# A change to a kernel

A Trainium2 kernel in raw Bass. Each change is traced through the code before it is run; then its result is given, and at the end why.

## The inputs

From the reference program:

~~~python
D_MODEL = 2048
BATCH = 1
SEQ = 256
DEPTH = 1
D_MIX = D_MODEL
D_RWKV = D_MIX // 2
RWKV_HEAD = 64
RWKV_HEADS = D_RWKV // RWKV_HEAD
D_POOL = D_MIX - D_RWKV
POOL_WINDOWS = (2, 4, 8, 16)
N_POOL_GROUPS = len(POOL_WINDOWS)
POOL_GROUP = D_POOL // N_POOL_GROUPS
DECAY_LORA = max(32, int(round(1.8 * D_RWKV ** 0.5 / 32)) * 32)
AAA_LORA = max(32, int(round(1.8 * D_RWKV ** 0.5 / 32)) * 32)
GATE_LORA = max(32, int(round(0.6 * D_RWKV ** 0.8 / 32)) * 32)
RWKV_SPLITS = (D_RWKV, 2 * D_RWKV, 3 * D_RWKV, 3 * D_RWKV + DECAY_LORA, 3 * D_RWKV + DECAY_LORA + AAA_LORA)
N_RWKV_COLS = 3 * D_RWKV + DECAY_LORA + AAA_LORA + GATE_LORA
D_IN = N_RWKV_COLS + D_POOL
D_FF = ((8 * D_MODEL // 3 + 255) // 256) * 256
CONV_WIDTH = 3
N_MOD = 6
RMS_EPS = 1e-6
GN_EPS = 64e-5
L2_EPS = 1e-12
D_CONV = D_MODEL // 2
N_HEADS = 16
N_KV_HEADS = 4
HEAD_DIM = 64
D_ATTN = N_HEADS * HEAD_DIM
D_KV = N_KV_HEADS * HEAD_DIM
WINDOW = 128
BLOCK = 128
ROPE_THETA = 10000.0
EPS = 1e-6
def setup_inputs(seed=0):
    out = dict(first_inputs(seed))
    for name, value in second_inputs(seed + 1).items():
        if name != "x":
            out[name + "_2"] = value
    return out
def setup_inputs(seed=0):
    import zlib
    import numpy as np
    out = dict(_drawn_inputs(seed))
    spreads = {}
    factors = {'a0': 3.887,
     'ln_x_w': 3.633,
     'ln_x_b': 8.0,
     'pool_b': 8.0,
     'conv_b': 7.147,
     'norm_mix_g_2': 2.962,
     'b_gate_2': 8.0,
     'sink_logits_2': 64.0,
     'norm_ffn_g_2': 14.03,
     'ffn_conv_b_2': 13.757,
     'norm_final_g_2': 7.875}
    for name, (base, spread) in spreads.items():
        noise = np.random.default_rng([zlib.crc32(name.encode()), seed]).standard_normal(out[name].shape)
        drawn = base * np.exp(spread * noise) if base else spread * noise
        out[name] = jnp.asarray(drawn.astype(out[name].dtype))
    for name, factor in factors.items():
        out[name] = (out[name] * factor).astype(out[name].dtype)
    return out
~~~

## The kernel

This version passes the check below. Parts that the changes do not touch are left out, as marked.

~~~python
from contextlib import ExitStack
import concourse.bass as bass
from concourse import mybir
ALU = mybir.AluOpType
ACT = mybir.ActivationFunctionType
AX = mybir.AxisListType
F32 = mybir.dt.float32
F32R = mybir.dt.float32r
P = 128
T = 256
DM = 2048
KT = DM // P
HEAD = 64
# ... lines 14 to 20 left out
CH = 64
# ... lines 22 to 24 left out
DKT = 15
# ... lines 26 to 92 left out
C_RES = {"ident": 0, "ones": 128, "headones": 256, "eps": 384, "rms_eps": 384, "gn_eps": 385}
# ... lines 94 to 103 left out
def quarters(s, n, part):
    if s == SEGMENTS - 1:
        return [2 * n + part] if n < SEG_HALVES else []
    first = n + n // 2
    return [first] if part == 0 else [first + 1] if n % 2 else []
# ... lines 109 to 132 left out
def blocks_program(nc, stream, x_in, param_in, lora_in, pool_w_in, pool_inv_in, res_in, wkv_in, att_in, out):
    with ExitStack() as ctx:
# ... lines 135 to 161 left out
        def layout(at=0):
# ... lines 163 to 189 left out
        zmat = rec("zmat", [P, 8, CH])
# ... lines 191 to 195 left out
        state = rec("state", [P, 2, 2, HEAD])
        faded = wssq[:, 0:2 * HEAD].rearrange("p (a n) -> p a n", a=2)
# ... lines 198 to 200 left out
        t2 = rec("t2", [P, 2, T])
# ... lines 202 to 228 left out
        row_norm, twice_norm, key_cols, group_cols = small[:, 26:28], small[:, 28:30], small[:, 0:8], small[:, 8:16]
        head_pair = res[:, 256:384].rearrange("p (h d) -> p h d", h=2)[:, :, 0]
        ident = res[:, 0:128]
# ... lines 232 to 240 left out
        bank = [ctx.enter_context(nc.psum_tensor(f"bank{n}", [P, 512], F32)) for n in range(4)]
        banks4 = ctx.enter_context(nc.psum_tensor("banks4", [P, 4, 512], F32))
        bank += [banks4[:, n] for n in range(4)]
        aux, ada = bank[2], bank[3]
        rstd, rstd_twice = aux[:, T:2 * T], ada[:, T:2 * T]
# ... lines 246 to 262 left out
        kk_cols, kk_wide, kk_scaled = sem("kk_cols"), sem("kk_wide"), sem("kk_scaled")
        gn_cols, gn_wide = sem("gn_cols"), sem("gn_wide")
# ... lines 265 to 272 left out
        inverse_ready = sem("inverse_ready")
        from_state, from_state_out, r_mm, r_ready, u_mm, u_ready = sem("from_state"), sem("from_state_out"), sem("r_mm"), sem("r_ready"), sem("u_mm"), sem("u_ready")
        s_mm, s_ready, y_mm, y_ready = sem("s_mm"), sem("s_ready"), sem("y_mm"), sem("y_ready")
        var_in, var_sum, gn_std, gn_out, mixed = (
            sem("var_in"), sem("var_sum"), sem("gn_std"), sem("gn_out"), sem("mixed"))
        pool_z, pool_mm, pool_out = sem("pool_z"), sem("pool_mm"), sem("pool_out")
        rot_mm, roped, vt_mm, vt_ready = sem("rot_mm"), sem("roped"), sem("vt_mm"), sem("vt_ready")
        score_mm, masked, shifted, expd, divided = sem("score_mm"), sem("masked"), sem("shifted"), sem("expd"), sem("divided")
        av_mm, av_ready = sem("av_mm"), sem("av_ready")
        kk_half, kk_raw, normed_y, convolved = sem("kk_half"), sem("kk_raw"), sem("normed_y"), sem("convolved")
        yahi_ready, ya_ready, merged, small_out = sem("yahi_ready"), sem("ya_ready"), sem("merged"), sem("small_out")
        pt_mm, pt_ready, o_mm, oahi_ready, oa_ready = sem("pt_mm"), sem("pt_ready"), sem("o_mm"), sem("oahi_ready"), sem("oa_ready")
        def tile_bank(t):
            if isinstance(t, tuple):
                return bank[((0, 1, 3, 7) if t[0] == "wout" else (4, 5, 6, 7))[t[1]]][:, :]
            for phase in ("up1", "up2"):
                n = t - FIRST_TILE[phase]
                if 0 <= n < TILES[phase]:
                    return bank[(0, 1, 4, 5)[n % 4]][:, :]
            n = t - FIRST_TILE["wout"]
            if 0 <= n < TILES["wout"]:
                return bank[(0, 1, 3, 7)[n % 4]][:, :]
            n = t - FIRST_TILE["ao"]
            if 0 <= n < TILES["ao"] and n % 4 < 2:
                return bank[(3, 7)[n % 4]][:, :]
            return bank[t % 2][:, :]
        def large_half(t):
            return tile_bank(t)[:, 0:T]
        def small_half(t):
            return tile_bank(t)[:, T:2 * T]
        def pcol(name, n, count=1):
            return par[:, bass.ds(PCOL[name] + n, count)] if not isinstance(n, int) else par[:, PCOL[name] + n:PCOL[name] + n + count]
        def one(t, n):
            if isinstance(n, int):
                return t[:, n]
            return t[:, bass.ds(n, 1)].rearrange("p o n -> p (o n)")
        def col(t, n):
            return t[:, n:n + 1] if isinstance(n, int) else t[:, bass.ds(n, 1)]
        def flat(t):
            return t.rearrange("p a b -> p (a b)")
        def half(e):
# ... lines 314 to 319 stand in the diff
            return t[:, n:n + 2] if isinstance(n, int) else t[:, bass.ds(n, 2)]
        FILLS = ["h1", "mixed", "h2", "u1", "gmix", "u2"]
        SUMS = ["x0", "x1", "x2", "x4", "x5"]
        READ_BEFORE = {"h1": 0, "mixed": 2 * (FIRST_CHUNK["wout"]), "h2": 2 * FIRST_CHUNK["up1"]}
        def make_chain(eng, counter):
            now = {"n": 0, "i": 0, "per": 0, "due": 0}
            def link(ins):
                now["n"] += 1
                ins.then_inc(counter, 1)
                eng.wait_ge(counter, now["n"] + now["per"] * now["i"])
            def enter(i, start, per):
                now["due"] = now["n"] + per
                now["n"] -= per * start
                now["i"], now["per"] = i, per
            def leave(start, times):
                per = now["per"]
                now["n"] += per * start
                assert now["n"] == now["due"], f"{now['n'] - now['due']} links more in the loop's body than said"
                now["n"] += per * (times - 1)
                now["i"], now["per"] = 0, 0
            return link, enter, leave
        block = ctx.enter_context(nc.Block())
        @block.sync
        def _(sp):
            sp.dma_start(par[:], param_in).then_inc(par_loaded, 16)
            sp.dma_start(res[:], res_in).then_inc(res_loaded, 16)
            def load(r):
                static, i, per = r
                dst = raw[:, static % RING].rearrange("p k n -> p (k n)")
                if isinstance(i, int):
                    src = stream[source(static + per * i)]
                else:
                    src = stream[bass.ds(per * i + source(static), 1)].rearrange("o p n -> p (o n)")
                sp.dma_start(dst, src).then_inc(raw_full[static % RING], 16)
            def load_four(phase):
                for n in range(4):
                    r = PLACE[FIRST_CHUNK[phase]] + n
                    freed(r - RING)
                    first, kt = RAW[0] if phase == "lora" else source(r - n), FOUR_ORDER[phase][4 * n]
                    src = stream[first:first + 4, :, kt * P:(kt + 4) * P].rearrange("j p n -> p j n")
                    dst = raw[:, r % RING].rearrange("p (j k) n -> p j (k n)", j=4)
# ... lines 361 to 399 left out
        def _(pe):
# ... lines 401 to 404 left out
            def blocks_product(k, t, blocks, pair, starts, stops, ready=None):
                for n, (b, kt) in enumerate(blocks):
# ... lines 407 to 410 left out
                    nc.tensor.matmul(tile_bank(t), wh, flat(pair[:, kt]), start=starts and n == 0, stop=False)
# ... lines 412 to 441 left out
            def ada_chunk(r, n):
# ... lines 443 to 447 left out
                for g in range(4):
                    mm = nc.tensor.matmul(ada[32 * g:32 * g + 32, :], crep[:, kt], src[:, 512 * g:512 * g + 512],
                                          start=kt == 0, stop=kt == KT - 1, tile_position=(0, 32 * g))
                mm.then_inc(ada_used, 1)
            def ada_turn(n):
                pe.wait_ge(ada_copied, n + 1)
                for b in range(4):
                    mm = nc.tensor.transpose(aux[:, b * P:(b + 1) * P], ada_row[:, b * P:(b + 1) * P], ident)
                mm.then_inc(ada_turned, 1)
            def stat(name):
# ... lines 458 to 470 left out
                token_sums(aux, ((ssq, one_col), (ft[:, 1], one_col))).then_inc(stat_ready, 1)
            def spread(dst, cols, signal):
                for b in range(2):
                    mm = nc.tensor.transpose(dst[:, b * P:(b + 1) * P], cols[:, b:b + 1].to_broadcast([P, P]), ident)
# ... lines 475 to 495 left out
            def lora_decay(j):
                if j >= 2:
                    pe.wait_ge(lora_out, 4 * (j - 2) + 4)
                for p in range(2):
                    for c in range(2):
                        d = (2 * j + p) * P + 64 * c
                        for w in range(2):
                            mm = nc.tensor.matmul(work[2 * (j % 2) + w][half(c), p * T:(p + 1) * T], lora_w[half(w), 0, d:d + 64],
                                                  lora_x[half(w), 0], start=True, stop=True, tile_position=(64 * w, 64 * c))
# ... lines 505 to 514 left out
            def hold(signal, value):
                pe.wait_ge(signal, value)
                pe.sem_inc(pe_held, 1)
            def products_step(g):
                hold(prep_done, g + 1)
                for j in range(4):
                    p, hh = j // 2, j % 2
                    for w in range(2):
                        for q in range(2):
                            rows, m = half(q), 4 * q + j
                            for e in range(2):
                                c = 2 * hh + e
                                dst = work[m // 2][half(e), (m % 2) * 256 + w * 128:(m % 2) * 256 + w * 128 + 128]
                                mm = nc.tensor.matmul(dst, bk[rows, p, w, c * CH:(c + 1) * CH],
                                                      ar[rows, p, c].rearrange("p a t -> p (a t)"), start=True, stop=True,
                                                      tile_position=(64 * q, 64 * e))
                            if hh == 1 and w == 1:
                                mm.then_inc(products, 1)
            def turn_step(g):
                pe.wait_ge(products_masked, 4 * g + 4)
                hold(token_shifted, LORA_CHUNKS + 6 + 6 * g)
                for n in range(12):
                    ph, w = n // 3, n % 3
                    p, hh = ph // 2, ph % 2
                    cols = slice(hh * P, hh * P + P)
                    dst = work[n // 4][:, (n % 4) * P:(n % 4 + 1) * P]
                    if w == 2:
                        mm = nc.tensor.matmul(dst, vraw[:, p, cols], centring[:], start=True, stop=True)
                    else:
                        mm = nc.tensor.transpose(dst, bk[:, p, w, cols], ident)
                    if n % 4 == 3:
                        mm.then_inc(turned, 1)
            def pairs(level, order):
                for ks in order:
                    for j in range(2):
                        for k in ks:
                            for e in range(2):
                                yield 2 * k + j, k, e, half_of(k, level, e)
# ... lines 553 to 555 left out
            def z_step(g, level):
                hold(level_ready, 6 * g + level + 1)
                if level == 0:
                    for m in range(8):
                        for e in range(2):
                            mm = nc.tensor.matmul(work[3][half(e), m * CH:(m + 1) * CH], bm[half(e), 0, m], eye[half(e), :],
                                                  start=True, stop=True, tile_position=(64 * e, 64 * e))
                else:
                    hold(level_done, 5 * g + level)
                    if level == 1:
                        hold(tok_ready, 3 * g + 3)
                    for m, k, e, t in pairs(level, PAIRS[level % 2]):
                        dst, cols = level_tile(k, level, m % 2)
                        mm = nc.tensor.matmul(dst[half(t), cols], bm[half(e), level % 2, m], tinvt[half(e), m], start=True,
                                              stop=True, tile_position=(64 * e, 64 * t))
                mm.then_inc(level_z, 1)
            def t_step(g, level):
                hold(level_zs, 5 * g + level)
                if level > 1:
                    hold(inverse_ready, 10 * g + 2 * level - 2)
                if level < 5:
                    for m, k, e, t in pairs(level, PAIRS[level % 2]):
                        dst, cols = level_tile(k, level, m % 2)
                        mm = nc.tensor.matmul(dst[half(e), cols], tinv[half(t), m], zmat[half(t), m], start=True,
                                              stop=True, tile_position=(64 * t, 64 * e))
                    mm.then_inc(level_t, 1)
                for m, k, e, t in pairs(level, ((0, 1), (3, 2))):
                    new = half_of(k, level + 1, e)
                    at = 128 * (k // 2) + CH * (m % 2)
                    mm = nc.tensor.matmul(work[2 if t == new else 3][half(new), at:at + CH], zmat[half(t), m], tinv[half(t), m],
                                          start=True, stop=True, tile_position=(64 * t, 64 * new))
                mm.then_inc(level_t, 1)
            def rows_of(c):
                hh, e = c // 2, c % 2
                return 64 * e, [(4 * q + 2 * p + hh, p, q, 2 * p + hh) for p in range(2) for q in range(2)]
            def av_step(g):
                hold(level_zs, 5 * g + 5)
                for hh in range(2):
                    for q in range(2):
                        for e in range(2):
                            for p in range(2):
                                at = (2 * hh + q) * CH
                                to = half_of(p, 0, e)
                                mm = nc.tensor.matmul(work[e][half(to), at:at + CH], nb[half(e), 4 * q + 2 * p + hh, 2],
                                                      tok[half(e), 2 * p + hh, 2, half(q)], start=True, stop=True,
                                                      tile_position=(64 * e, 64 * to))
                mm.then_inc(av_mm, 1)
            def r_step(g, c):
                hold(s_ready, 3 * g + c)
                for m, p, q, ph in rows_of(c)[1]:
                    to = half_of(p, 0, c % 2)
                    mm = nc.tensor.matmul(work[q][half(to), 256:256 + CH], ar[half(q), p, c, 0], state[half(q), c % 2, p],
                                          start=True, stop=True, tile_position=(64 * q, 64 * to))
                mm.then_inc(r_mm, 1)
                for p in range(2):
                    for q in range(2):
                        at = 2 * CH * c + p * CH
                        mm = nc.tensor.matmul(work[2][half(q), at:at + CH], state[half(q), c % 2, p], ar[half(q), p, c, 1],
                                              start=True, stop=True, tile_position=(64 * q, 64 * q))
                mm.then_inc(from_state, 1)
            def u_step(g, c):
                e = c % 2
                if c == 0:
                    hold(inverse_ready, 10 * g + 10)
                    hold(av_ready, g + 1)
                else:
                    hold(r_ready, 3 * g + c)
                for q in range(2):
                    for p in range(2):
                        at = half_of(p, 0, e)
                        src = av[half(at), 0, 0, q] if c == 0 else rs[half(at), e, q]
# ... lines 627 to 636 stand in the diff
                        cols = slice(64 * q, 64 * q + 64)
# ... lines 638 to 648 stand in the diff
                        for m, _, q, ph in heads[2 * p:2 * p + 2]:
                            rows = slice(64 * q, 64 * q + 64)
                            dst = work[3][rows, p * T + c * CH:p * T + (c + 1) * CH]
                            lhs = tok[e:e + 64, ph, 2, rows] if values is None else values[e:e + 64, 2 * p + q]
# ... lines 653 to 658 stand in the diff
            def head_columns(src):
# ... lines 660 to 671 stand in the diff
                if g == NGROUP - 1:
                    pe.wait_ge(mod_ready, 6)
                else:
                    pe.wait_ge(kk_scaled, g + 2)
# ... lines 676 to 685 stand in the diff
                head_columns(flat(t2[:])).then_inc(kk_sum, 1)
            def bonus_step(i):
                pe.wait_ge(bonus_in, i + 1)
                if i:
                    pe.wait_ge(gn_out, i)
                head_sum(t1).then_inc(bonus_sum, 1)
            def recurrence_step(n, g):
                first = {0: (products_step, ()), 1: (z_step, (0,)), 2: (t_step, (1,)), 3: (t_step, (2,)),
                         4: (t_step, (3,)), 5: (t_step, (4,)), 6: (t_step, (5,)), 7: (u_step, (0,)),
                         8: (r_step, (1,)), 10: (u_step, (2,)), 11: (r_step, (3,)), 13: (var_step, ())}
                then = {1: (z_step, (1,)), 2: (z_step, (2,)), 3: (z_step, (3,)), 4: (z_step, (4,)),
                        5: (z_step, (5,)), 6: (av_step, ()), 8: (u_step, (1,)), 9: (r_step, (2,)), 11: (u_step, (3,))}
                (first if g == NGROUP - 1 else then)[14] = (var_spread, ())
                states = {(7, 1): 0, (9, 0): 1, (10, 1): 2}
                for part, steps in ((0, first), (1, then)):
                    if (n, part) == (1, 0):
                        turn_step(g)
                    if n in steps:
                        step, more = steps[n]
# ... lines 705 to 713 stand in the diff
                k = 2 * FIRST_CHUNK["wkv"] + h
                t = FIRST_TILE["wkv"] + h // 2
                if h % 2 == 0 and q % 2 == 0:
                    tile_wait(t, 0, 0)
                if q % 2 == 0:
                    pe.wait_ge(lo_ready, k + 1)
                blocks = [(b, 8 * (h % 2) + b) for b in range(4 * (q % 2), 4 * (q % 2) + 4)]
                mm = blocks_product(k, t, blocks, act2, q % 4 == 0, q % 4 == 3)
                if q % 2 == 1:
                    mm.then_inc(half_used, 1)
            def opening():
                ada_chunk(ADA_PLACE[0], ADA0)
                for n in range(OPEN_FIRST, 16):
                    full_half("wkv", n, 0, 0, free=n < OPEN_FIRST + 4)
                    for j in LORA_AT.get(n, ()):
                        if j == 0:
                            pe.wait_ge(lora_loaded, 16)
                            pe.wait_ge(lora_act, 1)
                            pe.wait_ge(tile_sum, 4)
                        lora_decay(j)
                    if n == 6:
                        pe.wait_ge(lora_act, 3)
                    if 6 <= n <= 9:
                        lora_gate(n - 6)
                    for a in (1, 2) if n == OPEN_FIRST else (n,):
                        ada_chunk(ADA_PLACE[a], ADA0 + a)
                    if n == 6:
                        kk_step(0)
                    if n == 8:
                        kk_spread(0)
                    if n == 14:
                        bonus_step(0)
            def pool_step(j):
                pe.wait_ge(pool_z, j + 1)
                if j == 0:
                    pe.wait_ge(pool_loaded, 32)
                if j == 3:
                    pe.wait_ge(pool_out, 2)
                for d in range(2):
                    for k in range(2):
                        mm = nc.tensor.matmul(work[j % 3][:, d * T:(d + 1) * T], pool_w[:, j, k, d], mix[:, NR + 2 * j + k],
                                              start=k == 0, stop=k == 1)
                mm.then_inc(pool_mm, 1)
            def segment(s):
                last = s == SEGMENTS - 1
                for n in range(16):
                    steps = recurrence_step(n, s - 1)
                    for part in range(2):
                        for q in quarters(s, n, part):
                            quarter(s, q)
                        if part == 1 and n % 2 == 0 and not last:
                            for a in (n, n + 1):
                                ada_chunk(ADA_PLACE[KT * s + a], ADA0 + KT * s + a)
                        next(steps)
                        if n == 10 and part == 0 and not last:
# ... lines 769 to 822 left out
            for s in range(2):
                for p in range(2):
                    mm = nc.tensor.transpose(work[1][:, s * 256 + p * P:s * 256 + (p + 1) * P],
                                             qkv[:, 10 + p, s * P:(s + 1) * P], ident)
            mm.then_inc(vt_mm, 1)
            branches(1)
            def attend(n, i, kv):
# ... lines 830 to 833 left out
                if n == 1:
# ... lines 835 to 839 left out
                    for b in range(2):
                        for c in range(2):
                            for e in range(2):
                                at = b * P + 64 * c
                                mm = nc.tensor.matmul(work[1 + e][half(c), b * T:(b + 1) * T], qr[half(e), at:at + 64],
                                                      qkv[half(e), 8 + kv], start=True, stop=True, tile_position=(64 * e, 64 * c))
                                if b == 1 and c == 1:
                                    mm.then_inc(score_mm, 1)
                if n == 4:
                    pe.wait_ge(divided, j + 1)
                    for e in range(2):
                        for b in range(2):
                            for s in range(2):
                                mm = nc.tensor.transpose(work[1 + e][:, s * T + b * P:s * T + (b + 1) * P],
                                                         prob[:, e, b, s * P:(s + 1) * P], ident)
# ... lines 855 to 893 left out
        def _(act):
# ... lines 895 to 907 left out
            def std(name):
                act.wait_ge(stat_ready, SUMS.index(name) + 1)
                nc.scalar.activation(row_norm, aux[:, 0:2], ACT.Sqrt, bias=rms_eps, scale=1.0 / DM).then_inc(std_ready, 1)
# ... lines 911 to 936 left out
            nc.scalar.activation(crep[:], par[:, 0:KT].unsqueeze(2).to_broadcast([P, KT, 32]), ACT.Silu).then_inc(crep_ready, 1)
# ... lines 938 to 1000 left out
            def keys_out(g):
                act.wait_ge(av_mm, g + 1)
                nc.scalar.activation(av[:].rearrange("p e h q t -> p e (h q t)"), banks4[:, 0:2, 0:256], ACT.Copy).then_inc(av_ready, 1)
            def state_part(g, c):
                act.wait_ge(from_state, 3 * g + c)
                act.wait_ge(mixed, g)
                nc.scalar.activation(t2[:, :, c * CH:(c + 1) * CH], work[2][:, 2 * CH * c:2 * CH * (c + 1)].rearrange("p (a t) -> p a t", a=2),
                                     ACT.Copy).then_inc(from_state_out, 1)
            def variance_in(g):
                act.wait_ge(y_ready, g + 1)
                nc.scalar.activation(flat(zmat[:]), flat(t2[:]), ACT.Square).then_inc(var_in, 1)
            def group_std(g):
                act.wait_ge(var_sum, g + 1)
                nc.scalar.activation(group_cols, aux[:, 0:8], ACT.Sqrt, bias=gn_eps, scale=1.0 / HEAD).then_inc(gn_std, 1)
            def group_affine(g):
                act.wait_ge(gn_out, 1 + g)
                for p in range(2):
                    nc.scalar.activation(t2[:, p], t2[:, p], ACT.Identity, scale=pcol("ln_w", p + 2 * g), bias=pcol("ln_b", p + 2 * g))\
                        .then_inc(normed_y, 1)
            def decay_out(i):
                act.wait_ge(cumulated, i + 1)
                nc.scalar.activation(flat(ep[:]), flat(en[:]), ACT.Exp, scale=-EXP_HALF).then_inc(decays, 1)
                nc.scalar.activation(flat(ea[:]), flat(ea[:]), ACT.Exp, scale=-EXP_HALF).then_inc(decays, 1)
                act.wait_ge(decays, 2 + 3 * i)
                nc.scalar.activation(flat(en[:]), flat(en[:]), ACT.Exp, scale=EXP_HALF).then_inc(decays, 1)
            def square_keys(i):
                act.wait_ge(kk_raw, i + 1)
                nc.scalar.activation(flat(t2[:]), flat(kk), ACT.Square).then_inc(kk_sq, 1)
            def key_norm(i):
                act.wait_ge(kk_sum, i + 1)
                nc.scalar.activation(key_cols, aux[:, 0:8], ACT.Sqrt).then_inc(kk_norm, 1)
# ... lines 1032 to 1046 left out
            def segment(s):
                g, last = s - 1, s == SEGMENTS - 1
                for n in range(0 if s else OPEN_FIRST, 17):
# ... lines 1050 to 1071 left out
                    if last and n == 1:
                        act.dma_start(pool_w[:].rearrange("p g a b n -> p (g a b n)"), pool_w_in).then_inc(pool_loaded, 16)
                        act.dma_start(flat(pool_inv[:]), pool_inv_in).then_inc(pool_loaded, 16)
# ... lines 1075 to 1212 left out
            nc.scalar.activation(flat(vtok[:]), work[1][:, :], ACT.Copy).then_inc(vt_ready, 1)
            branches(1)
            def attend(n, i, kv):
# ... lines 1216 to 1224 left out
                if n == 4:
                    for e in range(2):
# ... lines 1227 to 1230 left out
                        nc.scalar.activation(flat(pt[:, 2 * e:2 * e + 2]), work[1 + e][:, :], ACT.Copy).then_inc(pt_ready, 1)
# ... lines 1232 to 1271 left out
        def _(dve):
# ... lines 1273 to 1295 left out
            def reciprocal_std(name):
                dve.wait_ge(std_ready, SUMS.index(name) + 1)
                nc.vector.reciprocal(row_norm, row_norm).then_inc(rows_ready, 1)
# ... lines 1299 to 1341 left out
            nc.vector.scalar_tensor_tensor(out=centring[:], in0=headones, scalar=-1.0 / HEAD, in1=ident, op0=ALU.mult, op1=ALU.add)\
                .then_inc(derived, 1)
            dve.wait_ge(derived, 4)
            def mod_columns(n):
                dve.wait_ge(ada_turned, n + 1)
                src = aux[:, :].rearrange("p (b g r) -> p g b r", b=4, g=4)[:, :, :, 0]
# ... lines 1348 to 1354 left out
            mod_columns(0)
            mod_columns(1)
            norm_scale(0, 1, "norm1_g")
            reciprocal_std("x0")
            spread_done("x0")
            cut_lo(0)
            cut_lo(1)
            fill_lo("h1", lambda n: col(gs[:, 0], n), 0, phase="lora")
            def token_shift(dst, t, mu):
                nc.vector.scalar_tensor_tensor(out=dst[:, 1:T], in0=joined[:, t % 2, 0:T - 1], scalar=mu, in1=dst[:, 1:T],
                                               op0=ALU.mult, op1=ALU.add).then_inc(token_shifted, 1)
            def join_first(j):
                if j >= 2:
                    dve.wait_ge(token_shifted, j - 1)
                join(joined[:, j % 2], "lora", j, four=True)
            def lora_shifted(j):
                dve.wait_ge(scaled, j + 1)
                token_shift(lora_x[:, j], j, pcol("mu", j))
            join_first(0)
            join_first(1)
            lora_shifted(0)
            join_first(2)
            lora_shifted(1)
            join_first(3)
            lora_shifted(2)
            def preparation(n, i):
                late = 1 if i else 0
                if n == 1:
                    if i == 0:
                        dve.wait_ge(lora_out, 4)
                        dve.wait_ge(wkv_loaded, 16)
                        link(nc.vector.tensor_copy(eye_pair.rearrange("p (m t) -> p m t", m=2), eye.unsqueeze(1).to_broadcast([P, 2, CH])))
                    for p in range(2):
                        ins = nc.vector.tensor_tensor_scan(en[:, p], scanmask, one(mix, p + 2 * i), 0.0, ALU.mult, ALU.add)
                        link(ins)
                    nc.vector.tensor_tensor(ea[:], en[:], kept(mix, 2 * i), ALU.subtract).then_inc(cumulated, 1)
                if n == 4 + 2 * late:
                    dve.wait_ge(token_shifted, LORA_CHUNKS + 2 + 6 * i)
                    nc.vector.tensor_scalar(kk[:, 0], kraw[:, 0], pcol("k_k", 2 * i), None, ALU.mult).then_inc(kk_half, 1)
                    dve.wait_ge(kk_half, i + 1)
                    nc.vector.tensor_scalar(kk[:, 1], kraw[:, 1], pcol("k_k", 2 * i + 1), None, ALU.mult).then_inc(kk_raw, 1)
# ... lines 1396 to 1402 stand in the diff
                    for p in range(2):
                        link(nc.vector.tensor_scalar(t1[:, p], one(aa, p + 2 * i), pcol("k_a", p + 2 * i), col(om_ka, p + 2 * i),
                                                     ALU.mult, ALU.add))
                    link(nc.vector.tensor_tensor(t1, t1, kraw[:], ALU.mult))
                if n == 9 + late:
                    dve.wait_ge(kk_wide, i + 1)
                    nc.vector.tensor_tensor(kk, kk, aux[:, :].rearrange("p (a t) -> p a t", a=2), ALU.mult).then_inc(kk_scaled, 1)
                    dve.wait_ge(kk_scaled, i + 1)
                    dve.wait_ge(decays, 3 * i + 3)
                    link(nc.vector.tensor_tensor(bk[:, :, 1], t1, en[:], ALU.mult))
                    link(nc.vector.tensor_tensor(bk[:, :, 0], kk, kept(aa, 2 * i), ALU.mult))
                    link(nc.vector.tensor_tensor(bk[:, :, 0], bk[:, :, 0], en[:], ALU.mult))
                if n == 10 + late:
                    link(nc.vector.scalar_tensor_tensor(out=t1[:, 0], in0=rraw[:, 0], scalar=pcol("r_k", 2 * i), in1=t1[:, 0],
                                                        op0=ALU.mult, op1=ALU.mult))
                    nc.vector.scalar_tensor_tensor(out=t1[:, 1], in0=rraw[:, 1], scalar=pcol("r_k", 2 * i + 1), in1=t1[:, 1],
                                                   op0=ALU.mult, op1=ALU.mult).then_inc(bonus_in, 1)
                if n == 14:
                    chunks = "p a (c t) -> p (a c) t"
                    arv = ar[:].rearrange("p a c w t -> p (a c) w t")
                    link(nc.vector.tensor_tensor(arv[:, :, 1], rraw[:].rearrange(chunks, c=4), ep[:].rearrange(chunks, c=4), ALU.mult))
                    link(nc.vector.scalar_tensor_tensor(out=arv[:, :, 0], in0=kk.rearrange(chunks, c=4), scalar=-1.0,
                                                        in1=ea[:].rearrange(chunks, c=4), op0=ALU.mult, op1=ALU.mult))
                    nc.vector.tensor_copy(dc[:].rearrange("p a c -> p (a c)"), ep[:].rearrange(chunks, c=4)[:, :, CH - 1])\
                        .then_inc(prep_done, 1)
            def bonus_value(i):
                dve.wait_ge(bonus_sum, i + 1)
                dve.wait_ge(token_shifted, LORA_CHUNKS + 6 + 6 * i)
                nc.vector.tensor_tensor(bv, aux[:, :].rearrange("p (a t) -> p a t", a=2), vraw[:], ALU.mult).then_inc(bonus_added, 1)
            def masked_products(g):
                for done, b in enumerate((0, 2, 1, 3)):
                    dve.wait_ge(products, 4 * g + done + 1)
                    nc.vector.tensor_tensor(nb[:, 2 * b:2 * b + 2].rearrange("p m (v w) t -> p (m v) (w t)", v=2),
                                            work[b][:, :].rearrange("p (m x) -> p m x", m=4),
                                            prodmask.unsqueeze(1).to_broadcast([P, 4, 128]), ALU.mult).then_inc(products_masked, 1)
            eyes = eye.unsqueeze(1).to_broadcast([P, 8, CH])
            eye_pairs = eye_pair.unsqueeze(1).unsqueeze(1).to_broadcast([P, 2, 2, 2 * CH])
            def mats(b):
                return b[:, :].rearrange("p (m t) -> p m t", m=8)
            def level_start(g):
                dve.wait_ge(level_ready, 6 * g + 1)
                link(nc.vector.tensor_tensor(tinv[:, 0:4], bm[:, 0, 0:4], eyes[:, 0:4], ALU.add))
                for e in range(2):
                    link(nc.vector.tensor_tensor(tinv[half(1 - e), 4:8], bm[half(e), 0, 4:8], eyes[half(e), 4:8], ALU.add))
                dve.wait_ge(level_z, 6 * g + 1)
                nc.vector.tensor_tensor(tinvt[:], mats(work[3]), eyes, ALU.add).then_inc(level_done, 1)
            def level_copy(g, level):
                dve.wait_ge(level_z, 6 * g + level + 1)
                nc.vector.tensor_tensor(four_pairs(zmat), level_out(level), eye_pairs, ALU.add).then_inc(level_zs, 1)
            def r_out(g, c):
                dve.wait_ge(r_mm, 3 * g + c)
                nc.vector.tensor_tensor(rs[:, c % 2], banks4[:, 0:2, 256:256 + CH], av[:, c % 2, c // 2], ALU.add).then_inc(r_ready, 1)
            def u_out(g, c):
                rows = half(c % 2)
                dve.wait_ge(u_mm, 4 * g + c + 1)
                nc.vector.tensor_copy(us[rows].rearrange("p (a q) t -> p a (q t)", a=2), banks4[rows, 0:2, 0:2 * CH])\
                    .then_inc(u_ready, 1)
            def s_out(g, c):
                dve.wait_ge(s_mm, 3 * g + c + 1)
                for p in range(2):
                    fresh, fade = work[2][:, p * HEAD:(p + 1) * HEAD], dc[:, p, c:c + 1]
                    new = state[:, (c + 1) % 2, p]
                    if c == 0:
                        ins = nc.vector.tensor_scalar(new, fresh, fade, None, ALU.mult)
                    else:
                        ins = nc.vector.scalar_tensor_tensor(out=new, in0=fresh, scalar=fade, in1=faded[:, p], op0=ALU.mult,
                                                             op1=ALU.add)
                ins.then_inc(s_ready, 1)
            def fade(g, c):
                dve.wait_ge(s_ready, 3 * g + c)
                for p in range(2):
                    ins = nc.vector.tensor_scalar(faded[:, p], state[:, c % 2, p], dc[:, p, c:c + 1], None, ALU.mult)
                link(ins)
            def y_out(g):
                dve.wait_ge(y_mm, 4 * g + 4)
                outputs = work[3][:, :].rearrange("p (a t) -> p a t", a=2)
                link(nc.vector.tensor_copy(t2[:, :, 0:CH], outputs[:, :, 0:CH]))
                dve.wait_ge(from_state_out, 3 * g + 3)
# ... lines 1481 to 1487 stand in the diff
            def finish_group(g):
                dve.wait_ge(normed_y, 2 * g + 2)
                link(nc.vector.tensor_tensor(t2[:], t2[:], bv, ALU.add))
                nc.vector.tensor_tensor(kept(mix, 2 * g), t2[:], kept(g_sb, 2 * g), ALU.mult).then_inc(mixed, 1)
            def recurrence(n, g):
                if n == 0:
                    masked_products(g)
                if n == 1:
                    level_start(g)
                    level_copy(g, 1)
                if 2 <= n <= 5:
                    level_copy(g, n)
                if n == 7:
                    u_out(g, 0)
                    s_out(g, 0)
                    fade(g, 1)
                if n == 8:
                    u_out(g, 1)
                if n == 9:
                    s_out(g, 1)
                    fade(g, 2)
                    r_out(g, 2)
                if n == 10:
                    u_out(g, 2)
                    s_out(g, 2)
                if n == 11:
                    u_out(g, 3)
                if n == 12:
                    y_out(g)
                if n == 13:
                    normalise(g)
                if n == (14 if g == NGROUP - 1 else 15):
                    scale_group(g)
                if n == (14 if g == NGROUP - 1 else 16):
                    finish_group(g)
            def joined_tile(s, m):
                t = FIRST_TILE["wkv"] + wkv_tile(s, m)
                pooled = m - 6 if s == 0 else m + 2
                kept_whole = s == SEGMENTS - 1 or m >= 6
                dve.wait_ge(half_used, 2 * FIRST_CHUNK["wkv"] + 2 * wkv_tile(s, m) + 2)
                halves = tile_bank(t).rearrange("p (h t) -> p t h", h=2)
# ... lines 1529 to 1536 left out
            def segment(s):
                last = s == SEGMENTS - 1
                for n in range(0 if s else OPEN_FIRST, 17):
# ... lines 1540 to 1555 left out
                    if s == 0 and 6 <= n <= 9:
                        j = n - 6
                        dve.wait_ge(lora_mm, 5 + j)
                        link(nc.vector.tensor_copy(flat(g_sb[:, 2 * j:2 * j + 2]), work[j][:, :]))
# ... lines 1560 to 1733 left out
            nc.vector.reciprocal(twice_norm, twice_norm).then_inc(twice_rows, 1)
# ... lines 1735 to 1786 left out
            def attend(n, i, kv):
# ... lines 1788 to 1794 left out
                if n == 1:
                    for e in range(2):
# ... lines 1797 to 1799 left out
                        nc.vector.scalar_tensor_tensor(out=flat(prob[:, e]), in0=work[1 + e][:, :], scalar=HEAD ** -0.5, in1=band,
# ... lines 1801 to 1803 left out
                    sink = pcol("sink", 8 * kv + 2 * i, 2).unsqueeze(2).to_broadcast([P, 2, 2])
# ... lines 1805 to 1808 left out
                if n == 3:
                    dve.wait_ge(expd, 5 * j + 5)
                    link(nc.vector.tensor_tensor(small[:, 12:16], small[:, 12:16], small[:, 8:12], ALU.add))
                    link(nc.vector.reciprocal(small[:, 12:16], small[:, 12:16]))
# ... lines 1813 to 1839 left out
            with dve.Fori(0, 4) as i:
                enter(i, 0, 8)
                for n in range(8):
# ... lines 1843 to 1845 left out
                    part = (n // 2) % 2
                    dve.wait_ge(small_out, n + 1 + 8 * i)
                    nc.vector.tensor_tensor(yb[:, 2 * part + n % 2], large_half(t), prob[:, part, n % 2], ALU.add)\
                        .then_inc(tile_sum, 1)
                    dve.wait_ge(tile_sum, t + 1 + 8 * i)
                    link(nc.vector.tensor_tensor(yb[:, 2 * part + n % 2], yb[:, 2 * part + n % 2], one(gates[:, :, n % 2], ct),
                                                 ALU.mult))
                    if n % 2 == 1:
                        nc.vector.tensor_tensor(ft[:, part], yb[:, 2 * part], yb[:, 2 * part + 1], ALU.add).then_inc(merged, 1)
                        dve.wait_ge(ahi_ready, 16 * FILLS.index("gmix") + n // 2 + 1 + 4 * i)
                        nc.vector.tensor_tensor(one(gated2[:, :, 1], ct), ft[:, part], one(gated2[:, :, 0], ct).bitcast(F32), ALU.subtract)\
# ... lines 1857 to 1872 left out
            for q in range(4):
                nc.vector.tensor_tensor(x[:, 4 * q:4 * q + 4], x[:, 4 * q:4 * q + 4],
                                        rstd.unsqueeze(1).to_broadcast([P, 4, T]), ALU.mult).then_inc(xnew, 1)
        @block.gpsimd
        def _(pool):
# ... lines 1878 to 1898 left out
            def levels(g):
                pool.wait_ge(products_masked, 4 * g + 4)
                for level in range(6):
# ... lines 1902 to 1904 left out
                    mask = cw[:, 256 + CH * level:256 + CH * (level + 1)].unsqueeze(1).to_broadcast([P, 8, CH])
# ... lines 1906 to 1912 left out
            for j in range(NPOOL):
# ... lines 1914 to 1922 left out
                link(nc.gpsimd.tensor_tensor(dst[:, :, 16:16 + T], src[:, :, 16:16 + T],
                                             pool_inv[:, j].unsqueeze(1).to_broadcast([P, 2, T]), ALU.mult))
# ... lines 1925 to 1936 left out
def _down_chunks(w):
# ... lines 1938 to 1941 left out
    for c in range(3):
        part = t[:, :, DKT * c:DKT * c + DKT]
        m = part.shape[2]
        out[:, c, :, 0:min(m, 8)] = part[:, :, 0:8]
        out[:, c, :, 8:8 + m - 8] = part[:, :, 8:m]
# ... lines 1947 to 1950 left out
def _constants():
# ... lines 1952 to 1961 left out
    half = HEAD // 2
# ... lines 1963 to 1973 left out
def kernel(**inputs):
# ... lines 1975 to 1987 left out
    cols = np.concatenate([np.arange(64 * h, 64 * h + 64) for h in order])
    q0 = 3 * DR
    q8 = _chunks(w_in2[:, q0:q0 + DR][:, cols])
# ... lines 1991 to 1994 left out
    wa = _chunks(np.concatenate([a["w_out_a_2"][0], a["w_o_attn_2"][0][cols]], 0))
# ... lines 1996 to 2004 left out
    at = 0
# ... lines 2006 to 2052 left out
~~~

## The check

Each version is built for the chip and then run in the instruction-level simulator with its race detector on. The run must end, and the outputs must be finite and agree with the reference within bounds. A version can fail by a data race, a semaphore race, a deadlock, NaN or inf, wrong values, a read of memory that it has not written, or a refusal by the build. The simulator fills memory that was never written with NaN and refuses most reads of bytes that still belong to an earlier tile.

## Change 1, to the kernel above

~~~diff
--- before.py
+++ after.py
@@ -314,6 +314,8 @@
             return slice(64 * e, 64 * e + 64)
         def level_out(level):
             return banks4[:, 0:2, 0:256].rearrange("p b (s x) -> p b s x" if level % 2 else "p b (s x) -> p s b x", s=2)
+        def by_head(t):
+            return t.rearrange("p a (b n) -> p (a b) n", n=HEAD)
         def four_pairs(t):
             return t[:].rearrange("p (a b m) t -> p a b (m t)", a=2, b=2)
         def kept(t, n):
@@ -627,10 +629,7 @@
                         mm = nc.tensor.matmul(work[p][half(e), q * CH:(q + 1) * CH], tinv[half(at), 4 * q + 2 * p + c // 2], src,
                                               start=True, stop=True, tile_position=(64 * at, 64 * e))
                 mm.then_inc(u_mm, 1)
-            def s_step(g, c):
-                hold(u_ready, 4 * g + c + 1)
-                if c:
-                    hold(from_state_out, 3 * g + c)
+            def s_products(g, c):
                 e, heads = rows_of(c)
                 for keys, values, pair in ((1, None, 0), (0, us, 0), (1, None, 1), (0, us, 1)):
                     for m, p, q, ph in heads[2 * pair:2 * pair + 2]:
@@ -638,11 +637,8 @@
                         rhs = tok[e:e + 64, ph, 2, cols] if values is None else values[e:e + 64, 2 * p + q]
                         mm = nc.tensor.matmul(work[2][cols, p * HEAD:(p + 1) * HEAD], tok[e:e + 64, ph, keys, cols], rhs,
                                               start=values is None, stop=values is not None, tile_position=(e, 64 * q))
-                mm.then_inc(s_mm, 1)
-            def y_step(g, c):
-                hold(u_ready, 4 * g + c + 1)
-                if c == 0:
-                    hold(av_ready, g + 1)
+                    yield mm
+            def y_products(g, c):
                 e, heads = rows_of(c)
                 for p in range(2):
                     for values in (None, us):
@@ -653,6 +649,24 @@
                             mm = nc.tensor.matmul(dst, lhs, nb[e:e + 64, m, 3 if values is None else 1],
                                                   start=values is None, stop=values is not None,
                                                   tile_position=(e, 64 * q))
+                        yield mm
+            def s_step(g, c):
+                hold(u_ready, 4 * g + c + 1)
+                if c:
+                    hold(from_state_out, 3 * g + c)
+                else:
+                    hold(av_ready, g + 1)
+                outputs = y_products(g, c - 1) if c else iter(())
+                for mm in s_products(g, c):
+                    y_last = next(outputs, None)
+                mm.then_inc(s_mm, 1)
+                if c:
+                    y_last.then_inc(y_mm, 1)
+            def y_step(g, c):
+                hold(u_ready, 4 * g + c + 1)
+                hold(y_mm, 4 * g + c)
+                for mm in y_products(g, c):
+                    pass
                 mm.then_inc(y_mm, 1)
             def head_sum(src):
                 return nc.tensor.matmul(aux[:, :], headones, flat(src[:, :]), start=True, stop=True)
@@ -660,12 +674,9 @@
                 for j in range(4):
                     mm = nc.tensor.matmul(aux[:, 2 * j:2 * j + 2], src[:, j * P:(j + 1) * P], head_pair, start=True, stop=True)
                 return mm
-            def spread_heads(cols):
+            def spread_heads(spread_out):
                 for j in range(4):
-                    for h in range(2):
-                        mm = nc.tensor.matmul(aux[HEAD * h:HEAD * h + HEAD, j * P:(j + 1) * P],
-                                              cols[:, 2 * j + h:2 * j + h + 1].to_broadcast([P, HEAD]), ident,
-                                              start=True, stop=True, tile_position=(0, HEAD * h))
+                    mm = nc.tensor.transpose(aux[:, j * P:(j + 1) * P], spread_out[:, j * P:(j + 1) * P], ident)
                 return mm
             def var_step(g):
                 pe.wait_ge(var_in, g + 1)
@@ -676,10 +687,10 @@
                 head_columns(flat(zmat[:])).then_inc(var_sum, 1)
             def var_spread(g):
                 pe.wait_ge(gn_cols, g + 1)
-                spread_heads(group_cols).then_inc(gn_wide, 1)
+                spread_heads(flat(zmat[:])).then_inc(gn_wide, 1)
             def kk_spread(i):
                 pe.wait_ge(kk_cols, i + 1)
-                spread_heads(key_cols).then_inc(kk_wide, 1)
+                spread_heads(flat(zmat[:] if i else t2[:])).then_inc(kk_wide, 1)
             def kk_step(i):
                 pe.wait_ge(kk_sq, i + 1)
                 pe.wait_ge(mod_ready, i + 2)
@@ -705,9 +716,8 @@
                         step(g, *more)
                     if (n, part) in states:
                         s_step(g, states[n, part])
-                        y_step(g, states[n, part])
-                    if (n, part) == (12, 0):
-                        y_step(g, 3)
+                    if (n, part) in ((11, 0), (12, 0)):
+                        y_step(g, n - 9)
                     yield part
             def quarter(s, q):
                 h = wkv_half(s, q // 2)
@@ -1396,7 +1406,8 @@
                 if n == 7 + 2 * late:
                     dve.wait_ge(kk_norm, i + 1)
                     link(nc.vector.tensor_scalar(key_cols, key_cols, L2_EPS, None, ALU.max))
-                    nc.vector.reciprocal(key_cols, key_cols).then_inc(kk_cols, 1)
+                    link(nc.vector.reciprocal(key_cols, key_cols))
+                    nc.vector.tensor_copy(zmat[:] if i else by_head(t2), key_cols.unsqueeze(2).to_broadcast([P, 8, HEAD])).then_inc(kk_cols, 1)
                 if n == 8:
                     if i == 0:
                         dve.wait_ge(lora_out, 16)
@@ -1481,7 +1492,8 @@
                 nc.vector.tensor_tensor(t2[:, :, CH:T], t2[:, :, CH:T], outputs[:, :, CH:T], ALU.add).then_inc(y_ready, 1)
             def normalise(g):
                 dve.wait_ge(gn_std, g + 1)
-                nc.vector.reciprocal(group_cols, group_cols).then_inc(gn_cols, 1)
+                link(nc.vector.reciprocal(group_cols, group_cols))
+                nc.vector.tensor_copy(zmat[:], group_cols.unsqueeze(2).to_broadcast([P, 8, HEAD])).then_inc(gn_cols, 1)
             def scale_group(g):
                 dve.wait_ge(gn_wide, g + 1)
                 nc.vector.tensor_tensor(flat(t2[:]), flat(t2[:]), aux[:, :], ALU.mult).then_inc(gn_out, 1)
~~~

### Trace

1. The hunks, in order.
- `by_head`: a view of `t2` [P, 2, 256] as [P, 8, 64].
- `s_step` becomes the generator `s_products`; its holds and its `s_mm` increment move out.
- `y_step` becomes the generator `y_products`; its holds (`u_ready`, `av_ready`) and its `y_mm` increment move out.
- New `s_step` interleaves state products of chunk c (`work[2]`) with output products of chunk c-1 (`work[3]`). New `y_step` holds on `u_ready` and `y_mm`.
- `spread_heads`: eight matmuls become four 128×128 transposes into `aux`, reading `zmat` or `t2`.
- Schedule: `y_step` leaves (7,1), (9,0), (10,1) and runs at (11,0) for c=2 and (12,0) for c=3.
- `preparation`: a linked reciprocal, then a VectorE copy of `key_cols` into `zmat` (i>0) or `t2` (i=0), carrying `kk_cols`.
- `normalise`: likewise `group_cols` into `zmat`, carrying `gn_cols`.

2. Counts of `y_mm` and `s_mm`. Each generator yields four times. For g=0: (7,1) `s_step(0)` gives `s_mm` 1. (9,0) `s_step(1)` gives `s_mm` 2 and `y_mm` 1. (10,1) `s_step(2)` gives `s_mm` 3 and `y_mm` 2. (11,0) `y_step(2)` holds `y_mm` ≥ 2 and raises it to 3. (12,0) holds 3 and raises it to 4. `y_out` waits 4g+4 = 4. For g=1 the holds are 6 and 7 and the total is 8. The counts agree. After the fourth s yield, `next(outputs)` issues the fourth y pair, so all 8+8 matmuls are issued. The increments sit on matmuls of their own, and all are TensorE increments on matmuls that finish in program order.

3. Row tiles in one bank. `s_products(c)` uses row tile `e = 64*(c%2)` into `work[2]`; `y_products(c-1)` uses the other row tile into `work[3]`. The Trainium skill, "PSUM — Partial Sum Buffer", states that two row tiles must not write one bank together without synchronisation. Within one `s_step` the two row tiles target different banks. Across steps:
- y(0), tile 0, against y(1), tile 64, both in `work[3]`. `s_step(2)` holds `from_state_out` ≥ 3g+2, which follows `from_state` of `r_step(2)` at (9,1), a matmul issued after y(0).
- y(1) against y(2): `hold(y_mm, 4*g+2)` closes it. y(2) against y(3): the hold on 4g+3.
- `r_step(2)` writes `work[2]` right after the s(1) group, but holds `s_ready` ≥ 3g+2, which follows `s_mm`.
- y(0) after earlier `work[3]` users: `u_step(0)` held `inverse_ready` ≥ 10g+10 and `av_ready`.

4. Accumulation groups. The s groups start with `start=True` in `work[2]`, the y groups in `work[3]`. A start clears bits only in its own bank, so interleaving leaves each group's bits alone. Within each bank the order start pair, accumulate pair, for p=0 then p=1, is the order of the removed code.

5. Is `us` overwritten before the delayed y reads it? y(c-1) reads `us[e:e+64]` with e by parity of c-1. `u_out(g, c)` writes `us[half(c % 2)]`, the other half. The next writer of the same half is `u_out(c+1)`, which waits `u_mm` ≥ 4g+c+2.
- y(0) is issued at (9,0); `u_step(2)` comes at (10,0), later.
- y(1) is issued at (10,1); `u_step(3)` comes at (11,1) and writes rows 64-127.
- y(2) at (11,0) reads rows 0-63, next written in group g+1.

The Trainium skill, "TensorE: Matmul & The Clock Gate", states that matmuls start and end in program order. So `u_mm` covers each read. For the data itself, `hold(u_ready, 4g+c+1)` covers chunk c-1.

6. The y outputs are read by `y_out` only after `y_mm` ≥ 4g+4. `state_part` reads `work[2]` under `from_state`, and `s_step` keeps its `from_state_out` hold. `nb` and `tok` are rewritten only in the next group, after `products` and `turned`, both later matmuls.

7. Values of the spread. `key_cols[t, 2j+h]` is broadcast to [P, 8, 64], so flat column (2j+h)·64+n holds it. Block j has columns h·64+n. Its transpose gives `aux[64h+n, 128j+t] = cols[t, 2j+h]`, the same as the removed matmuls. Operands are an SBUF source, `ident`, and a PSUM destination, the form of `ada_turn`. The dtype of `zmat` is set inside `rec`, which is left out. The copy has shape [P, 8, 64] on both sides, with one SBUF input.

8. `normalise` writing `zmat`. Earlier accesses are `variance_in` (ScalarE write, `var_in`) and `var_step` (TensorE read, `var_sum`). Then `group_std` raises `gn_std`, and `normalise` waits on it. The linked reciprocal precedes the copy. `var_spread` waits `gn_cols`. The next writer, `level_copy` of g+1, follows `scale_group`'s wait on `gn_wide` on VectorE. That chain holds.

9. Keys, i=0, in `t2`. `square_keys` writes `t2`, and `kk_step` reads it and raises `kk_sum`. `key_norm` raises `kk_norm`, and the copy waits for it at n=7. `kk_spread(0)` reads under `kk_cols`. The next write, `state_part(0,1)`, follows `from_state`, a later matmul. No live data is lost.

10. Keys, i>0, in `zmat`. Preparation i runs in segment i beside recurrence g=i-1, and the copy stands at n = 7+2 = 9. Is `zmat` still live? Its last recurrence readers are the matmuls of `t_step(g,5)` at (6,0). VectorE at n=7 runs `u_out(g,0)`, waiting `u_mm` ≥ 4g+1 from `u_step(0)` at (7,0), a later matmul. VectorE's own last write, `level_copy(5)`, raised `level_zs`, which TensorE held on before that `u_mm`. Both are ordered before n=9.

After the copy, TensorE's `kk_spread(i)` reads `zmat` under `kk_cols`. Its call lies behind `n == 10 and part == 0 and not last`, whose body is left out. The next writer is `variance_in`, waiting `y_ready`, raised in `y_out` at n=12. By then VectorE has passed `wait_ge(kk_wide, i+1)` at n = 9+1 = 10. `y_mm` ≥ 4g+4 also comes from matmuls at (12,0). The read ends before the overwrite.

11. Why `t2` is not used for i>0: `state_part` fills it from n=8. The diff avoids it through `zmat[:] if i`. This needs `i` as a Python integer, and `late = 1 if i else 0` and `if i == 0` in the same function use it so.

12. Link counts. Two links are added. `leave` asserts counts only inside `enter`/`leave` loops. `recurrence` tests `g == NGROUP - 1` and `segment` tests `s == 0`, so these run unrolled, and `link` keeps its running count.

13. Deadlock. The new holds wait on `y_mm` raised by earlier TensorE matmuls, and on `av_ready` g+1, already met in `u_step(0)`. For c=0 `hold` is called twice, where it was called three times before. For g, old calls were s: 1+2+2 = 5, y: 2+1+1+1 = 5, total 10. New calls are s: 2+2+2 = 6, y: 2+2 = 4, total 10. So `pe_held` keeps its total. `s_mm` now fires on a matmul with two y matmuls behind it in another bank, which `s_out` does not touch.

14. Weighing. No printed line gives a fault. The riskiest new access is the VectorE copy into `zmat` at n=9, closed before by `dve.wait_ge(u_mm, 4 * g + c + 1)` and after by `dve.wait_ge(kk_wide, i + 1)`. Next is the row-tile sharing of `work[3]`, closed by `hold(y_mm, 4 * g + c)` and the `from_state_out` hold. The dtype of `zmat` stays unseen. The forecast is a pass.

Verdict before the run: it passes the check (chance of passing: 77 in 100).

### Result

The version passed the check. It also gave the right result on a Trainium2 chip.

## Why change 1 passed

A near version failed with a data race:

~~~text
PsumBankConflict: PSUM bank conflict (core 0): PE WRITE(banks4) and the earlier PE WRITE(banks4) both use PSUM bank 7, partitions 0-31, and nothing orders them: the earlier instruction is PE instruction #1170 and engine PE is only synchronized with PE instructions through #1169. PSUM collision: two Tensor Engine matmuls from different row tiles (stationary operands at SBUF partitions 64 and 0, tiling mode 64x64) write the same PSUM bank quadrant (partitions 0-63 and 0-63) without ordering. The PE array runs different row tiles of one tiling mode concurrently; on trn2 this is NRT error 1004 (PSUM_COLLISION) at 4 or more fp32 columns per matmul and silently wrong sums at 1-2 columns.
[cut]
~~~

From that version to this one:

~~~diff
--- before.py
+++ after.py
@@ -665,4 +665,5 @@
             def y_step(g, c):
                 hold(u_ready, 4 * g + c + 1)
+                hold(y_mm, 4 * g + c)
                 for mm in y_products(g, c):
                     pass
~~~

The tightest place is `work[3]`, where `y_products(g, c)` uses row tile 64·(c % 2), so consecutive chunks write the same bank from different row tiles. The Trainium skill, "PSUM — Partial Sum Buffer", gives the rule: two row tiles writing one bank and quadrant need synchronisation, and program order alone does not give it. The message states the same rule.

Before the change, `hold(u_ready, 4 * g + c + 1)` separated them, because `u_step(c)` was issued after chunk c-1's outputs. Now chunk 1's outputs are issued inside `s_step(2)` at (10,1), after `u_step(2)`, so that hold no longer covers them when `y_step(2)` starts at (11,0). `r_step(3)` comes between and holds `s_ready` ≥ 3g+3, but that reaches back only to the matmul carrying `s_mm`, and two tile-64 output matmuls follow it.

This fits the message: synchronized through #1169 (likely the `s_mm` matmul), conflict with #1170 (likely the next output matmul, q=0, partitions 0-63). Bank 7 is likely `work[3]`, whose definition is left out.

`hold(y_mm, 4 * g + c)` closes the gap: for c=2 it waits for 4g+2, the increment from `y_last.then_inc(y_mm, 1)` on chunk 1's last output matmul. Each write is 64 fp32 columns, in the range where the skill reports error 1004; the near version on a chip: not run.

The trace in hindsight. Step 3 decided it: it set chunk 1's outputs against chunk 2's in `work[3]` and closed the pair with the `y_mm` hold. Step 9 is wrong on one point: the next write of `t2` after `kk_spread(0)` is not `state_part(0,1)` but `square_keys(1)`, whose squares `kk_step(1)` must read from `t2` before `state_part` fills it. Its conclusion stands, since `square_keys(1)` waits for `kk_raw` ≥ 2, which VectorE raises only after its wait on `kk_wide` ≥ 1. Step 14 ranked the `zmat` copy as the riskier access; the near version's run points to `work[3]`. The pass settles the doubt over the dtype of `zmat` from step 7. Several steps rested on left-out lines: step 3 (the increments of `inverse_ready`), step 6 (the writer of `tok`), steps 9 and 11 (the calls of `state_part`), step 10 (the call of `kk_spread` for i>0) and step 12 (where `enter` and `leave` are used).

To carry over. When matmuls are moved later or interleaved with another group, list each pair of writes to one PSUM bank from different row tiles, not only consecutive ones. Where the two also share a quadrant and a tiling mode, check that a TensorE wait or an explicit drain stands between them, and that a wait traces back to an increment on the last matmul of the earlier tile or on a later matmul, not to one issued just before it.
